# A change to a kernel

A Trainium2 kernel in raw Bass. Each change is traced through the code before it is run; then its result is given, and at the end why.

## The inputs

From the reference program:

~~~python
D_MODEL = 1024
BATCH = 1
SEQ = 128
DEPTH = 4
DEC_BATCH = 1
DEC_SEQ = 128
PAST_LEN = 128
GRID_W = 64
MIXER_KINDS = ('attn', 'mlstm', 'gla')
N_MIXERS = 3
EPS = 1e-6
ATT_HEADS = 16
ATT_KV_HEADS = 4
ATT_GROUP = ATT_HEADS // ATT_KV_HEADS
HEAD_DIM = D_MODEL // ATT_HEADS
WINDOW = 128
Q_BLOCK = 128
ROPE_BASE = 10000.0
MLSTM_HEADS = 8
MLSTM_DK = D_MODEL // MLSTM_HEADS
MLSTM_DV = 2 * D_MODEL // MLSTM_HEADS
MLSTM_CHUNK = 64
CONV_W = 3
GLA_HEADS = 4
GLA_DK = D_MODEL // 2 // GLA_HEADS
GLA_DV = D_MODEL // GLA_HEADS
GLA_GATE_RANK = 16
GLA_TAU = 16.0
GLA_CHUNK = 16
N_EXPERTS = 16
N_GROUPS = 4
EXPERTS_PER_GROUP = N_EXPERTS // N_GROUPS
TOP_K = 2
D_EXPERT = D_MODEL // 2
kernel_name = 'hybrid_dit_attn_mlstm_gla_moe_step'
~~~

The reference program's inputs, by name, type and shape:

~~~text
x_prompt: float32 [1, 128, 1024]
x_sample: float32 [1, 128, 1024]
cache_k_0: float32 [1, 128, 4, 64]
cache_v_0: float32 [1, 128, 4, 64]
state_mlstm_C_1: float32 [1, 2, 8, 256, 128]
state_mlstm_n_1: float32 [1, 2, 8, 128]
state_mlstm_m_1: float32 [1, 2, 8]
state_gla_S_2: float32 [1, 2, 4, 128, 256]
cache_k_3: float32 [1, 128, 4, 64]
cache_v_3: float32 [1, 128, 4, 64]
c: float32 [1, 1024]
c_ctx: float32 [1024]
w_mod: float32 [4, 1024, 6144]
b_mod: float32 [4, 6144]
norm1_g: float32 [4, 1024]
norm2_g: float32 [4, 1024]
final_g: float32 [1024]
router_w: float32 [1024, 16]
router_b: float32 [16]
moe_wg: float32 [4, 16, 1024, 512]
moe_wu: float32 [4, 16, 1024, 512]
moe_wd: float32 [4, 16, 512, 1024]
attn0_w_qkv: float32 [1024, 1536]
attn0_sink: float32 [16]
attn0_w_o: float32 [1024, 1024]
mlstm1_w_in: float32 [1024, 6176]
mlstm1_b_gates: float32 [32]
mlstm1_conv: float32 [3, 2048]
mlstm1_norm_g: float32 [2048]
mlstm1_w_out: float32 [2048, 1024]
gla2_w_in: float32 [1024, 3072]
gla2_w_a1: float32 [2, 1024, 16]
gla2_w_a2: float32 [2, 16, 512]
gla2_b_a: float32 [2, 512]
gla2_norm_g: float32 [1024]
gla2_w_out: float32 [1024, 1024]
attn3_w_qkv: float32 [1024, 1536]
attn3_sink: float32 [16]
attn3_w_o: float32 [1024, 1024]
~~~

## The kernel

This version passes the check below. Parts that the changes do not touch are left out, as marked.

~~~python
from contextlib import ExitStack
import numpy as np
import concourse.bass as bass
from concourse import mybir
F32 = mybir.dt.float32
I32 = mybir.dt.int32
BF16 = mybir.dt.bfloat16
ALU = mybir.AluOpType
ACT = mybir.ActivationFunctionType
AX = mybir.AxisListType
P = 128
D = 1024
T = 128
N2 = 2 * T
KD = D // P
DEPTH = 4
EPS = 1e-6
HEADS, KV, HD = 16, 4, 64
MH, MDK, MDV = 8, 128, 256
GH, GDK, GDV = 4, 128, 256
# ... lines 21 to 23 left out
NPAIR = NE // 2
RING = 6
# ... lines 26 to 29 left out
    cols, at = [], 0
# ... lines 31 to 40 left out
    half, nf = HD // 2, HD // 4
# ... lines 42 to 83 left out
def mod_parts(g):
    parts = []
# ... lines 86 to 89 left out
def mod_done(g):
    return sum(1 + len(part[4]) for h in range(g + 1) for part in mod_parts(h))
def plan_chunks():
    chunks = []
    mod = lambda l, lo, hi: [("mod", l, c) for c in range(lo, hi)]
    chunks += mod(0, 0, 4)
    chunks += [("qkv", 0, 2)] + mod(0, 4, 8) + [("qkv", 0, 0)] + mod(0, 8, 12) + [("qkv", 0, 1)] + mod(1, 0, 4)
    chunks += [("wo", 0, 0), ("wo", 0, 1)]
# ... lines 98 to 105 stand in the diff
            chunks += [("s0", 2, 0)] + [("gout", 2, c) for c in range(2)]
        if l == 3:
            chunks += [("qkv", 3, c) for c in (2, 0, 1)] + mod(3, 8, 12) + [("wo", 3, c) for c in range(2)]
        chunks += [(w, l, p + NPAIR * e) for p in range(NPAIR) for w in ("wg", "wu", "wd") for e in range(2)]
    return chunks
# ... lines 111 to 134 stand in the diff
    "vector_step": ["zero_rows", "prm", "a_ropek0", "l_abs", "l_rows", "l_ac", "g_sm", "g_am0", "g_am1", "g_am2", "g_at_sb0", "g_at_sb1", "g_rn0", "g_rn1",
                    "a_ropek3", "y_sum"],
    "scalar_step": ["cs", "l_gp_sb", "l_rowexp", "l_n_sb", "g_u_sb", "g_se", "g_gate", "g_root0", "g_root1", "y_sq0", "y_sq1", "y_sq2", "y_sq3", "y_root"],
}
def turned(m):
    return 2 * m if m else 1
# ... lines 141 to 148 left out
STEP = {name: (sem, i + 1) for sem, names in STEPS.items() for i, name in enumerate(names)}
def program(nc, I, O):
    with ExitStack() as ctx:
# ... lines 152 to 154 left out
        def S(name):
            name = STEP[name][0] if name in STEP else name
            if name not in sems:
                sems[name] = ctx.enter_context(nc.semaphore(name))
            return sems[name]
        PS = ctx.enter_context(nc.psum_tensor("PS", [P, 8, 512], F32))
        ring = sb("ring", [P, RING, 8, 512])
        CN = sb("consts", [P, NCONST])
        PRM = sb("prm", [P, NPR])
        X = sb("X", [P, KD, N2])
        HS = sb("HS", [P, 2, KD, N2])
        H, SQ = HS[:, 0], HS[:, 1]
# ... lines 167 to 174 left out
        M0 = sb("M0", [40, 2])
        EXI = sb("EXI", [1, 24], I32)
# ... lines 177 to 182 stand in the diff
        def shaped(v, shape):
            if len(shape) == 2:
# ... lines 185 to 190 left out
        def ar(at, *shape):
            n = int(np.prod(shape))
            assert at + n <= ARN, (at, shape)
            return shaped(arena[:, at:at + n], shape)
        def sq(at, *shape):
            return shaped(SQ[:, :, :].rearrange("p a b -> p (a b)")[:, at:at + int(np.prod(shape))], shape)
        def sm(at, *shape):
            return shaped(small[:, at:at + int(np.prod(shape))], shape)
# ... lines 199 to 201 left out
        def prm(name, n, off=0):
            return PRM[:, PR[name] + off:PR[name] + off + n]
        def bank(b, lo=0, hi=512):
            return PS[:, b, lo:hi]
# ... lines 206 to 208 left out
        def last(ap, n):
# ... lines 210 to 212 left out
        ident, ones = c_("ident"), c_("ones")
# ... lines 214 to 216 left out
        HT = ar(0, 2, 1024)
# ... lines 218 to 225 left out
        WB = ar(7424, 2, 2, SLOTS)
        RT = ar(7680, 1920)
# ... lines 228 to 234 stand in the diff
        KC = ar(4096, 256)
        VX = ar(4352, 3, KV, HD + 1)
# ... lines 237 to 243 left out
        mQK = ar(0, 16, N2)
# ... lines 245 to 253 stand in the diff
        mNL = sm(624, 1)
        mCOL = ar(17152, 6, 16)
        mSUM = ar(17248, 2, 16)
        mR = ar(17280, 2, 16)
        mSCR = ar(17312, 16)
        mNQ = ar(17328, 16)
# ... lines 260 to 266 stand in the diff
        mGP = sq(768, N2)
# ... lines 268 to 289 left out
        def serial(eng):
            count = {}
            def run(ins, sem):
                sem = STEP[sem][0] if sem in STEP else sem
                ins.then_inc(S(sem), 1)
                count[sem] = count.get(sem, 0) + 1
                eng.wait_ge(S(sem), count[sem])
            return run
        def wait(eng, sem, v):
            if not isinstance(v, int) or v > 0:
                eng.wait_ge(S(sem), v)
        def after(eng, name):
            eng.wait_ge(S(name), STEP[name][1])
        def landed(pe, n):
            pe.wait_ge(S(f"landed{SLOT[n]}"), 16 * LOADS[n])
            return slot_view(CHUNKS[n][0], SLOT[n])
        def slot_view(kind, slot):
            v = ROOM[slot]
            if kind in ("wd", ):
                return v.rearrange("p (k n) -> p k n", k=4)
            if kind == "c0":
                return v.rearrange("p (k n) -> p k n", k=32)
            if kind == "s0":
                return v[:, 0:2048].rearrange("p (k n) -> p k n", k=8)
            return v.rearrange("p (k n) -> p k n", k=8)
        def used(n):
            kind, l, c = CHUNKS[n]
            a = l // 3
            return {"mod": lambda: ("mod_rows", 12 * l + c + 1),
                    "qkv": lambda: ("a_kv", 2 * a + 2) if c == 2 else ("a_q", 16 * a + 8 * c + 7),
# ... lines 320 to 325 stand in the diff
                    "gout": lambda: ("g_y", 4 * c + 4),
                    "wg": lambda: ("up", 2 * (NPAIR * l + c % NPAIR) + 1),
                    "wu": lambda: ("up", 2 * (NPAIR * l + c % NPAIR) + 2),
                    "wd": lambda: ("down", 2 * (NPAIR * l + c % NPAIR) + 2)}[kind]()
        def src_of(kind, l, c):
            def cols(w, j, r=0):
# ... lines 332 to 351 left out
        def expert_weights(kind, l, e, order="(p k)"):
# ... lines 353 to 358 left out
        @block.sync
# ... lines 360 to 365 stand in the diff
                    wait(sp, *used(BEHIND[n]))
                sp.dma_start(slot_view(kind, SLOT[n]), src_of(kind, l, c)).then_inc(S(f"landed{SLOT[n]}"), 16)
            n = 0
            for l in range(DEPTH):
# ... lines 370 to 372 left out
                def early():
                    if l == 1:
                        sp.wait_ge(S("l_hn"), 16)
# ... lines 376 to 395 left out
                with sp.If(nx > 0):
                    for j in range(3):
                        wait(sp, *used(n - RING - SPARE + j))
                    with sp.Fori(0, nx) as i:
                        e = sp.value_load(EXI[0:1, bass.ds(i, 1)], min_val=0, max_val=NE - 1)
                        sp.wait_ge(S("x_down"), before + i)
                        for j, w in enumerate(("wg", "wu", "wd")):
                            sp.dma_start(slot_view(w, SLOT[n - RING - SPARE + j]), expert_weights(w, l, e, "(k p)" if w == "wd" else "(p k)")).then_inc(S(f"x_landed{j}"), 16)
# ... lines 404 to 448 left out
        def _(act):
            run = serial(act)
            A = nc.scalar.activation
            def load(dst, src, sem):
                act.dma_start(dst, src).then_inc(S(sem), 16)
# ... lines 454 to 476 left out
            def mods(g):
                act.wait_ge(S("mod_rows"), ORDER.index(MODS[g][-1]) + 1)
                run(A(MP[g], bank(7), ACT.Copy), "mod_sb")
# ... lines 480 to 493 left out
            def attention(a, l):
# ... lines 495 to 510 left out
                def probs(m):
# ... lines 512 to 514 left out
                    wait(act, "a_p", 8 * a + m - 1)
# ... lines 516 to 520 left out
                def turned_probs(m):
                    act.wait_ge(S("a_pt"), 16 * a + turned(m))
                    wait(act, "a_pv", 8 * a + m)
# ... lines 524 to 544 left out
            def mlstm():
# ... lines 546 to 550 left out
                run(A(E, E, ACT.Ln, bias=1.0), "l_ln")
# ... lines 552 to 563 stand in the diff
                    if i == 7:
# ... lines 565 to 613 stand in the diff
                        run(A(mJ, mZ[s][:, h], ACT.Square, accum_out=mSS[:, s, h:h + 1]), "scalar")
                def state(h):
                    act.wait_ge(S("l_c"), h + 1)
                    wait(act, f"out_C{h % 2}", 32 * (h // 2))
# ... lines 618 to 620 left out
                def root(half):
                    run(A(mRT[:, :, 4 * half:4 * half + 4], mSS[:, :, 4 * half:4 * half + 4], ACT.Sqrt, bias=c_("eps"), scale=1.0 / MDV), "l_root")
                def scaled(half):
# ... lines 624 to 656 stand in the diff
                act.wait_ge(S("out"), 64)
# ... lines 658 to 660 left out
                for j in range(2):
                    act.wait_ge(S(f"out_C{j}"), 16 * MH)
            def gla():
                after(act, "g_u")
                run(A(gU, PS[0:64, 4, 0:N2], ACT.Copy), "g_u_sb")
                def qk(m):
                    act.wait_ge(S("g_qk"), m + 1)
                    dst = (gQ if m < 4 else gK)[:, 2 * (m % 4):2 * (m % 4) + 2]
                    run(A(dst, bank(m % 4, 0, N2).rearrange("p (s t) -> p s t", s=2), ACT.Copy,
                          scale=GDK ** -0.5 if m < 4 else 1.0), "g_qk_sb")
# ... lines 671 to 708 left out
                def root(half):
                    run(A(gRT[:, :, 2 * half:2 * half + 2], gSS[:, :, 2 * half:2 * half + 2], ACT.Sqrt, bias=c_("eps"), scale=1.0 / GDV), f"g_root{half}")
                def scaled(half):
                    after(act, f"g_rn{half}")
                    for s in range(2):
                        run(A(gZ[:, s, 2 * half], bank(2 * half, GDV * s, GDV * s + GDV), ACT.Copy, scale=gRN[:, s, 2 * half:2 * half + 1]), "g_za")
# ... lines 715 to 787 left out
        def _(pe):
            mm, tp = pe.matmul, pe.transpose
            def group(out, pairs, sem=None, first=True, final=True):
                pairs = list(pairs)
                for i, (a, b) in enumerate(pairs):
                    ins = mm(out, a, b, start=first and i == 0, stop=final and i == len(pairs) - 1)
                if sem:
                    ins.then_inc(S(sem), 1)
                return ins
            def tile(w, m):
                return [w[:, k, P * m:P * m + P] for k in range(KD)]
# ... lines 799 to 828 left out
                ins.then_inc(S("mod_cols"), 1)
# ... lines 830 to 837 stand in the diff
                for _ in range(n):
# ... lines 839 to 842 left out
            def attention(a, l):
# ... lines 844 to 865 left out
                def scores(m):
                    pe.wait_ge(S("a_rope"), 8 * a + m + 1)
                    wait(pe, "a_p", 8 * a + m - 1)
                    for j in range(2):
                        b, p0 = 2 * (m % 2) + j, HD * j
                        mm(bank(b, 0, T), QT[p0:p0 + HD, m, 0:T], KDUP[p0:p0 + HD, m // 2, 0], start=True, stop=True)
                        ins = mm(bank(b, T, 3 * T), QT[p0:p0 + HD, m, T:N2], KDUP[p0:p0 + HD, m // 2, 1:3].rearrange("p a b -> p (a b)"), start=True, stop=True)
                    ins.then_inc(S("a_s"), 1)
# ... lines 874 to 943 left out
                pe.wait_ge(S("mod"), mod_done(l + 1))
# ... lines 945 to 950 left out
            def out_proj(sem, base, n0, src, r, begun=0):
                for c in range(2):
                    w = landed(pe, n0 + c)
                    for m in range(4 * c, 4 * c + 4):
# ... lines 955 to 957 left out
                        group(bank(m % 4, 0, N2), list(zip(tile(w, m % 4), [src[:, k] for k in range(KD)]))[k0:], sem, first=(k0 == 0))
            def mlstm():
# ... lines 960 to 965 left out
                def gates():
                    after(pe, "l_gp_sb")
# ... lines 968 to 973 stand in the diff
                        wait(pe, "l_raw", m - 3)
# ... lines 975 to 1097 stand in the diff
                    for r in range(2):
                        w = landed(pe, POS["mout", 1, (c, r)])
                        for m in range(4):
                            if r == 0:
                                if c:
# ... lines 1103 to 1110 stand in the diff
                            if r:
                                ins.then_inc(S("l_y"), 1)
# ... lines 1113 to 1123 left out
            def gla():
# ... lines 1125 to 1129 left out
                def qk(c):
                    w = landed(pe, POS["gin", 2, c])
                    for m in range(4):
                        wait(pe, "g_qk_sb", 4 * c + m - 3)
# ... lines 1134 to 1421 left out
        def _(v):
# ... lines 1423 to 1427 left out
            run(v.tensor_copy(PRM[:, :], bank(4, 0, NPR)), "prm")
# ... lines 1429 to 1434 left out
            def mods(g):
                v.wait_ge(S("mod_cols"), g + 1)
                n = len(MODS[g])
                rows = bank(7, 0, 8 * n).rearrange("p (j c s) -> p c j s", j=4, s=2)
                for l, lo, hi, at, scales in mod_parts(g):
                    m = MC[:, l % 2].rearrange("p (c j s) -> p c j s", j=4, s=2)[:, lo:hi]
                    bias = prm("bm", 4 * (hi - lo), 48 * l + 4 * lo).rearrange("p (c j) -> p c j", j=4)
# ... lines 1442 to 1445 left out
            def norm(n, l=None, vec=None):
                v.wait_ge(S("x"), KD * (n + 1))
                v.wait_ge(S("root"), n + 1)
                def xn(k):
                    tt(H[:, k], X[:, k], RS[:, 1], ALU.mult).then_inc(S("xn"), 1)
# ... lines 1451 to 1455 left out
                for k in range(KD):
                    if n and k + 1 < KD:
                        xn(k + 1)
                    if l is not None:
# ... lines 1460 to 1466 stand in the diff
                    stt(X[:, m, T:N2], y[:, T:N2], mod_col(l, vec, m, 1), X[:, m, T:N2], ALU.mult, ALU.add).then_inc(S("x"), 1)
            def attention(a, l):
# ... lines 1469 to 1479 left out
                def maxima(m):
# ... lines 1481 to 1485 left out
                    wait(v, "a_exp", 5 * (8 * a + m))
                    run(tt(ASD, sk, AM2, ALU.subtract), "dve")
                    run(ts(ANM[:, m % 2], AM2, -1.0, None, ALU.mult), "a_neg")
                def turned_probs(m):
                    v.wait_ge(S("a_pt"), 16 * a + turned(m))
                    wait(v, "a_pv", 8 * a + m)
# ... lines 1492 to 1520 left out
            def mlstm():
# ... lines 1522 to 1532 left out
                def both(dst, src, init, op1, ones_=ones):
                    for d in range(2):
                        for s in range(2):
                            rows = slice(32 * d, 32 * d + 8)
# ... lines 1537 to 1546 left out
                for d in range(2):
                    t = T - 1 if d == 0 else 0
# ... lines 1549 to 1554 stand in the diff
                    y3 = mQK[:, m].rearrange("p (s t) -> p s t", s=2)
                    w = [prm("conv", 1, 16 * j + m) for j in range(3)]
# ... lines 1557 to 1571 stand in the diff
                    for s in range(2):
                        w = mW[:, s, d, 4 * hg:4 * hg + 4]
                        run(stt(w, w, 1.0, mid(c_(("ge", "le")[d]), 4), ALU.min, ALU.mult), "dve")
                def weights(hg):
                    for s in range(2):
                        v.wait_ge(S("l_st"), 2 * hg + s + 1)
                        for d in range(2):
# ... lines 1579 to 1585 stand in the diff
                    both_s = [t.rearrange("p s (d h) -> p s d h", d=2)[:, :, :, 4 * hg:4 * hg + 4] for t in (mSUM, mR, mCOL[:, 2:4])]
# ... lines 1587 to 1592 left out
                def join(hg):
                    for s in range(2):
                        for h in range(4 * hg, 4 * hg + 4):
# ... lines 1596 to 1602 stand in the diff
                    run(stt(mZ[1][:, h], bank(b + 1, MDV, 2 * MDV), mSCR[:, 8 + h:9 + h], mZ[1][:, h], ALU.mult, ALU.add), "dve")
                    run(tt(mZ[1][:, h], mZ[1][:, h], bank(b, MDV, 2 * MDV), ALU.add), "l_z1")
                def scale(half):
                    v.wait_ge(S("l_root"), half + 1)
                    run(v.reciprocal(mRN[:, :, 4 * half:4 * half + 4], mRT[:, :, 4 * half:4 * half + 4]), "l_rn")
                    for h in range(4 * half, 4 * half + 4):
                        run(ts(mZ[1][:, h], mZ[1][:, h], mRN[:, 1, h:h + 1], None, ALU.mult), "l_zs1")
# ... lines 1610 to 1635 stand in the diff
                for d in range(2):
# ... lines 1637 to 1653 left out
                def diff(i):
                    d, blk, lo, hi = gla_block(i)
# ... lines 1656 to 1663 left out
                for i in range(2 * NB):
                    if i + 1 < 2 * NB:
                        diff(i + 1)
                    d, blk, lo, hi = gla_block(i)
                    wait(v, "g_a", NB if i == NB else i - 1)
# ... lines 1669 to 1701 left out
                def scaled(half):
                    h = 2 * half + 1
                    after(v, f"g_root{half}")
                    run(v.reciprocal(gRN[:, :, 2 * half:2 * half + 2], gRT[:, :, 2 * half:2 * half + 2]), f"g_rn{half}")
                    for s in range(2):
                        run(ts(gZ[:, s, h], bank(h, GDV * s, GDV * s + GDV), gRN[:, s, h:h + 1], None, ALU.mult), "g_zv")
# ... lines 1708 to 1881 left out
OUTS = [("y_prompt", (1, T, D)), ("y_sample", (1, T, D)), ("cache_k_0", (1, T, KV, HD)), ("cache_v_0", (1, T, KV, HD)),
# ... lines 1883 to 1891 left out
    O = {k: nc.dram_tensor(f"out_{k}", s, F32, kind="ExternalOutput").ap() for k, s in OUTS}
# ... lines 1893 to 1895 left out
~~~

## The check

Each version is built for the chip and then run in the instruction-level simulator with its race detector on. The run must end, and the outputs must be finite and agree with the reference within bounds. A version can fail by a data race, a semaphore race, a deadlock, NaN or inf, wrong values, a read of memory that it has not written, or a refusal by the build. The simulator fills memory that was never written with NaN and refuses most reads of bytes that still belong to an earlier tile.

## Change 1, to the kernel above

~~~diff
--- before.py
+++ after.py
@@ -98,8 +98,9 @@
     for l in range(DEPTH):
         if l == 1:
             for c in range(12):
+                chunks += {4: [("c0", 1, 0)], 8: [("mz", 1, 0)]}.get(c, [])
                 chunks += [("min", 1, c)] + ([("mod", *u) for u in MODS[2][2 * c:2 * c + 2]] if c < 8 else [])
-            chunks += [("c0", 1, 0)] + [("mout", 1, (c, r)) for c in range(2) for r in range(2)]
+            chunks += [("mout", 1, (c, r)) for c in range(2) for r in range(2)]
         if l == 2:
             for c in range(6):
                 chunks += [("gin", 2, c)] + [("mod", *u) for u in MODS[3][GMODS[c]:GMODS[c + 1]]]
@@ -111,24 +112,32 @@
 CHUNKS = plan_chunks()
 POS = {chunk: n for n, chunk in enumerate(CHUNKS)}
 SPARE = 3
+HELD = {("mout", 1, (0, 0)): ("c0", 1, 0), ("mout", 1, (0, 1)): ("mz", 1, 0)}
 def plan_slots():
-    slot, behind, count, last, loads, ring = [], [], [], {}, {}, 0
+    slot, behind, count, last, loads, ring, held = [], [], [], {}, {}, 0, {}
     for n, (kind, l, _) in enumerate(CHUNKS):
         q = n - POS["wg", l, 0] if kind in ("wg", "wu", "wd") else None
         if q is not None and q < SPARE:
             at = RING + q
         elif q is not None and q >= RING + SPARE:
             at = slot[n - RING - SPARE]
+        elif CHUNKS[n] in HELD:
+            at = held.pop(HELD[CHUNKS[n]])
         else:
+            while ring % RING in held.values():
+                ring += 1
             at, ring = ring % RING, ring + 1
+        if CHUNKS[n] in HELD.values():
+            held[CHUNKS[n]] = at
         slot.append(at)
         behind.append(last.get(at))
-        loads[at] = loads.get(at, 0) + 1
+        loads[at] = loads.get(at, 0) + (kind != "mz")
         count.append(loads[at])
         last[at] = n
     return slot, behind, count
 SLOT, BEHIND, LOADS = plan_slots()
 WARM = (4, 4, 3, 1)
+PRESUM = (1, 5, 7)
 STEPS = {
     "tensor_step": ["prmT", "a_rotk0", "a_dup0", "l_gp", "l_g", "l_at", "l_kt", "l_n",
                     "g_u", "g_at0", "g_at1", "a_rotk3", "a_dup3"],
@@ -177,6 +186,7 @@
         IDX = sb("IDX", [P, NPAIR], I32)
         TID = sb("TID", [P, 2], BF16)
         HR = nc.dram_tensor("token_rows", (N2, D), F32).ap()
+        GR = nc.dram_tensor("gate_rows", (2 * MH, N2), F32).ap()
         small = sb("small", [P, 640])
         ARN = 17800
         arena = sb("arena", [P, ARN])
@@ -228,7 +238,7 @@
         ROOM = [ring[:, r].rearrange("p a b -> p (a b)") for r in range(RING)] + [arena[:, 9608 + 4096 * e:13704 + 4096 * e] for e in range(2)] + [HS[:, :].rearrange("p a b c -> p (a b c)")]
         FG = ROOM[0][:, 0:D]
         YSS, YR = sm(0, 2, 2), sm(8, 2)
-        MP = [ar(8000, 512), ar(8000, 512), ar(12288, 512), sq(1536, 512), ar(8000, 512)]
+        MP = [ar(8000, 512), ar(8000, 512), ar(8192, 512), sq(1536, 512), ar(8000, 512)]
         QT = ar(0, 8, N2)
         KR = ar(2048, 2, N2)
         KDUP = ar(2560, KV, 3, T)
@@ -245,9 +255,10 @@
         mKW = ar(2048, MH, 2, T)
         mV = ar(4096, 2, 2048)
         mO = ar(8192, 16, N2)
-        mW = ar(12288, 2, 2, MH, T)
+        mBC = ar(12288, 2, MH * 2 * T)
+        mW = arena[:, 12288:16384].rearrange("p (d h s t) -> p s d h t", d=2, h=MH, s=2)
         mRM = ar(16384, 3, N2)
-        mHN = [mQK[:, m] for m in range(8)] + [ar(6144, 8, N2)[:, m] for m in range(8)]
+        mHN = [sq(0, 8, N2)[:, m] for m in range(8)] + [ar(6144, 8, N2)[:, m] for m in range(8)]
         mRAW = sq(0, 4, N2)
         mROW = sq(1024, 4, N2)
         mSC, mEM = sm(0, N2), sm(256, N2)
@@ -260,7 +271,8 @@
         mSS = ar(17344, 2, MH)
         mRT = ar(17360, 2, MH)
         mRN = ar(17376, 2, MH)
-        mZ = [HS[:, s].rearrange("p a b -> p (a b)").rearrange("p (h n) -> p h n", h=MH) for s in range(2)]
+        MZ = POS["mz", 1, 0]
+        mZ = [ROOM[SLOT[MZ]][:, MH * MDV * s:MH * MDV * (s + 1)].rearrange("p (h n) -> p h n", h=MH) for s in range(2)]
         mCO = [RS[:, :, :].rearrange("p a b -> p (a b)").rearrange("p (j d k) -> p j d k", j=2, d=2), sm(0, 2, 2, T)]
         mJ = WGT[:, 0:256]
         mWG = WGT[:, 0:256].rearrange("p (k n) -> p k n", k=KD)
@@ -320,6 +332,7 @@
                     "wo": lambda: ("a_y", 8 * a + 4 * c + 4),
                     "min": lambda: [("l_qk", 4 * c + 4), ("l_v", 2 * c - 6), ("l_o", 4 * c - 28)][c // 4],
                     "c0": lambda: ("l_h", MH),
+                    "mz": lambda: ("l_zt", MH),
                     "mout": lambda: ("l_y", 4 * c[0] + 4) if c[1] else ("l_y0", c[0] + 1),
                     "gin": lambda: ("g_qk", 4 * c + 4) if c < 2 else ("g_v", 2 * c - 2) if c < 4 else ("g_r", 4 * c - 12),
                     "s0": lambda: ("g_o", GH),
@@ -360,6 +373,8 @@
         def _(sp):
             def load(n):
                 kind, l, c = CHUNKS[n]
+                if kind == "mz":
+                    return
                 if n == 1:
                     sp.wait_ge(S("load_p"), 16 * 11)
                 if BEHIND[n] is not None:
@@ -552,12 +567,45 @@
                 def silu(m):
                     act.wait_ge(S("l_conv"), m + 1)
                     run(A(mQK[:, m], mQK[:, m], ACT.Silu), "l_qk_sb")
+                def row_exps():
+                    after(act, "l_rows")
+                    for d in range(2):
+                        load(GR[MH * d:MH * d + MH], mROW[32 * d:32 * d + MH, 0], "l_row_copy")
+                    run(A(mSC[0:40], mRM[0:40, 2], ACT.Exp, scale=-1.0), "scalar")
+                    run(A(mEM[0:40], mRM[0:40, 1], ACT.Exp, scale=-1.0), "scalar")
+                    run(A(mROW[0:40, 2, 0:T], mROW[0:40, 0, 0:T], ACT.Exp, bias=mNL[0:40]), "l_rowexp")
+                    for d in range(2):
+                        t = T - 1 if d == 0 else 0
+                        load(O["m"][0, d].rearrange("(h o) -> h o", o=1), mRM[32 * d:32 * d + 8, 1, t:t + 1], "out")
+                def row_spread():
+                    act.wait_ge(S("l_row_copy"), 32)
+                    for d in range(2):
+                        load(mBC[:, d], GR[MH * d:MH * d + MH].rearrange("h t -> (h t)").partition_broadcast(P), "l_row_copy")
                 for m in range(16):
                     act.wait_ge(S("l_qk"), m + 1)
                     wait(act, "l_conv", m - 3)
                     run(A(mRAW[:, m % 4], bank(m % 4, 0, N2), ACT.Copy), "l_raw")
+                    if m == 2:
+                        row_exps()
+                    if m == 4:
+                        row_spread()
                     if m >= 2:
                         silu(m - 2)
+                def keys_turned(u):
+                    c0 = slot_view("c0", SLOT[POS["c0", 1, 0]])
+                    act.wait_ge(S("l_c0t"), u + 1)
+                    run(A(c0[:, 4 * u:4 * u + 4], bank(u % 4).rearrange("p (a b) -> p a b", a=4), ACT.Copy), "l_c0")
+                def decays(q):
+                    hg, d = q // 2, q % 2
+                    for j in range(4):
+                        c = 8 * d + 4 * hg + j
+                        for s in range(2):
+                            run(A(mW[:, s, d, 4 * hg + j], mW[:, s, d, 4 * hg + j], ACT.Exp, bias=mCOL[:, s, c:c + 1]), "l_w")
+                def lead(hg):
+                    act.wait_ge(S("l_r"), hg + 1)
+                    for s in range(2):
+                        for h in range(4 * hg, 4 * hg + 4):
+                            run(A(mW[:, s, 0, h], mW[:, s, 0, h], ACT.Copy, scale=mR[:, s, h:h + 1]), "l_pf")
                 for i in range(8):
                     act.wait_ge(S("l_v"), i + 1)
                     run(A(mV[:, i % 2, 512 * (i // 2):512 * (i // 2) + 512], bank(4 + i % 2), ACT.Copy), "l_v_sb")
@@ -565,49 +613,27 @@
                         mods(2)
                     if i < 2:
                         silu(14 + i)
-                after(act, "l_rows")
-                run(A(mSC[0:40], mRM[0:40, 2], ACT.Exp, scale=-1.0), "scalar")
-                run(A(mEM[0:40], mRM[0:40, 1], ACT.Exp, scale=-1.0), "scalar")
-                run(A(mROW[0:40, 2, 0:T], mROW[0:40, 0, 0:T], ACT.Exp, bias=mNL[0:40]), "l_rowexp")
-                for d in range(2):
-                    t = T - 1 if d == 0 else 0
-                    load(O["m"][0, d].rearrange("(h o) -> h o", o=1), mRM[32 * d:32 * d + 8, 1, t:t + 1], "out")
-                c0 = slot_view("c0", SLOT[POS["c0", 1, 0]])
-                def lead(hg, parts=(0, 1)):
-                    act.wait_ge(S("l_r"), hg + 1)
-                    for s in parts:
-                        for h in range(4 * hg, 4 * hg + 4):
-                            run(A(mW[:, s, 0, h], mW[:, s, 0, h], ACT.Copy, scale=mR[:, s, h:h + 1]), "l_pf")
-                after(act, "l_ac")
-                for q in range(4):
-                    hg, d = q // 2, q % 2
-                    if q == 3:
-                        lead(0)
-                    act.wait_ge(S("l_mb"), q + 1)
-                    for j in range(4):
-                        c = 8 * d + 4 * hg + j
-                        for s in range(2):
-                            rows = bank(4 + 2 * (q % 2) + j // 2, N2 * (j % 2) + T * s, N2 * (j % 2) + T * s + T)
-                            run(A(mW[:, s, d, 4 * hg + j], rows, ACT.Exp, bias=mCOL[:, s, c:c + 1]), "l_w")
-                    for m in range(4 * q, 4 * q + 4):
-                        act.wait_ge(S("l_o"), m + 1)
-                        run(A(mO[:, m], bank(m % 2, 0, N2), ACT.Sigmoid), "l_o_sb")
-                        if q in (1, 2):
-                            u = m - 4
-                            act.wait_ge(S("l_c0t"), u + 1)
-                            run(A(c0[:, 4 * u:4 * u + 4], bank(2 + u % 2).rearrange("p (a b) -> p a b", a=4), ACT.Copy), "l_c0")
-                        if m == 13:
-                            act.wait_ge(S("l_st"), 4)
-                            after(act, "l_kt")
-                            for h in range(MH):
-                                for e in range(2):
-                                    run(A(mKW[:, h, e], bank(2 + h // 4, T * (h % 4), T * (h % 4) + T), ACT.Copy, scale=mCOL[:, 5, 8 * e + h:8 * e + h + 1]), "l_kw")
+                        for u in range(4 * i, 4 * i + 4):
+                            keys_turned(u)
+                    if i in (2, 3):
+                        if i == 2:
+                            after(act, "l_ac")
+                            act.wait_ge(S("l_row_copy"), 64)
+                        decays(2 * i - 4)
+                        decays(2 * i - 3)
+                    if i in (6, 7):
+                        lead(i - 6)
                 def turned(u):
                     act.wait_ge(S("l_pt"), u + 1)
-                    run(A(mW[:, u % 2, 1, 4 * (u // 2):4 * (u // 2) + 4], bank((6, 7, 4, 5)[u]).rearrange("p (j t) -> p j t", j=4), ACT.Copy), "l_pt_sb")
+                    run(A(mW[:, u % 2, 1, 4 * (u // 2):4 * (u // 2) + 4], bank(u).rearrange("p (j t) -> p j t", j=4), ACT.Copy), "l_pt_sb")
+                def key_weights():
+                    after(act, "l_kt")
+                    for h in range(MH):
+                        for e in range(2):
+                            run(A(mKW[:, h, e], bank(6 + h // 4, T * (h % 4), T * (h % 4) + T), ACT.Copy, scale=mCOL[:, 5, 8 * e + h:8 * e + h + 1]), "l_kw")
                 def first(h):
                     act.wait_ge(S("l_h"), h + 1)
-                    run(A(mZ[1][:, h], bank((1, 3, 7)[h % 3], 0, MDV), ACT.Copy, scale=mSCR[:, h:h + 1]), "l_z1a")
+                    run(A(mZ[1][:, h], bank(2 * (h % 2) + 1, 0, MDV), ACT.Copy, scale=mSCR[:, h:h + 1]), "l_z1a")
                 def second(h):
                     act.wait_ge(S("l_z1"), h + 1)
                     for s in range(2):
@@ -624,33 +650,23 @@
                     act.wait_ge(S("l_rn"), half + 1)
                     for h in range(4 * half, 4 * half + 4):
                         run(A(mZ[0][:, h], mZ[0][:, h], ACT.Copy, scale=mRN[:, 0, h:h + 1]), "l_zs0")
-                turned(0)
-                turned(1)
-                lead(1, (0,))
-                first(0)
-                lead(1, (1,))
-                first(1)
-                first(2)
-                second(0)
-                first(3)
-                run(A(sm(636, 1)[0:1], eps1, ACT.Sqrt), "scalar")
-                turned(2)
-                turned(3)
-                second(1)
-                first(4)
-                second(2)
-                first(5)
-                second(3)
-                root(0)
-                first(6)
-                scaled(0)
-                second(4)
-                first(7)
-                second(5)
-                second(6)
-                second(7)
-                root(1)
-                scaled(1)
+                wait(act, *used(BEHIND[MZ]))
+                for m in range(16):
+                    if m < 2:
+                        turned(2 * m)
+                        turned(2 * m + 1)
+                    act.wait_ge(S("l_o"), m + 1)
+                    run(A(mO[:, m], bank(4 + m % 2, 0, N2), ACT.Sigmoid), "l_o_sb")
+                    if m == 1:
+                        key_weights()
+                    if 2 <= m < 10:
+                        first(m - 2)
+                    if 3 <= m < 11:
+                        second(m - 3)
+                    if m in (6, 10):
+                        root(m // 4 - 1)
+                    if m in (7, 11):
+                        scaled(m // 4 - 1)
                 for h in range(MH):
                     state(h)
                 after(act, "l_n")
@@ -830,8 +846,11 @@
             def sumsq(n):
                 if n:
                     pe.wait_ge(S("mod"), mod_done((n + 1) // 2))
-                for k in range(KD):
+                parts = (0, 6, 7) if n in PRESUM else range(KD)
+                for k in parts:
                     pe.wait_ge(S("sq"), KD * n + k + 1)
+                    if n in PRESUM and k == 0:
+                        pe.wait_ge(S("x"), KD * (n + 1))
                     ins = mm(bank(7 if n else 5, 0, N2), ones, SQ[:, k], start=(k == 0), stop=(k == KD - 1))
                 ins.then_inc(S("sumsq"), 1)
             def warm(n):
@@ -968,6 +987,32 @@
                     for g in range(2):
                         ins = mm(PS[0:40, 5, N2 * g:N2 * g + N2], c_("foldg")[:, 40 * g:40 * g + 40], mGP, start=True, stop=True)
                     ins.then_inc(S("l_g"), 1)
+                def columns():
+                    rows = [mRM[0:40, 0, 0:T], mRM[0:40, 0, T:N2], mEM[0:40, 0:T], mEM[0:40, T:N2], mSC[0:40, T:N2], mROW[0:40, 2, 0:T]]
+                    after(pe, "l_rows")
+                    after(pe, "l_rowexp")
+                    for i, row in enumerate(rows):
+                        tp(bank(6, 40 * i, 40 * i + 40), row, ident[0:40, 0:40])
+                    pe.wait_ge(S("l_qk_sb"), MH)
+                    for h in range(MH):
+                        ins = mm(bank(6, 256 + 2 * h, 258 + 2 * h), mQK[:, h, T:N2], prm("n0", 16).rearrange("p (d h) -> p d h", d=2)[:, :, h], start=True, stop=True)
+                    ins.then_inc(S("l_at"), 1)
+                def scores(hg):
+                    pe.wait_ge(S("l_qk_sb"), 16)
+                    pe.wait_ge(S("l_c0"), MH)
+                    for s in range(2):
+                        for j in range(4):
+                            h = 4 * hg + j
+                            ins = mm(bank(2 * hg + s, T * j, T * j + T), mQK[:, h, T * s:T * s + T], mQK[:, 8 + h, T * s:T * s + T], start=True, stop=True)
+                        ins.then_inc(S("l_st"), 1)
+                c0 = slot_view("c0", SLOT[POS["c0", 1, 0]])
+                def turn_c0(lo, hi):
+                    landed(pe, POS["c0", 1, 0])
+                    for u in range(lo, hi):
+                        wait(pe, "l_c0", u - 3)
+                        for j in range(4):
+                            ins = tp(bank(u % 4, P * j, P * j + P), c0[:, 4 * u + j], ident)
+                        ins.then_inc(S("l_c0t"), 1)
                 for c in range(4):
                     w = landed(pe, POS["min", 1, c])
                     for m in range(4 * c, 4 * c + 4):
@@ -975,123 +1020,82 @@
                         group(bank(m % 4, 0, N2), zip(tile(w, m % 4), [H[:, k] for k in range(KD)]), "l_qk")
                         if m == 0:
                             gates()
-                        if m == 3:
-                            after(pe, "l_abs")
+                        if m == 11:
+                            columns()
                     mod_run(2, 2 * c, 2 * c + 2)
+                after(pe, "l_abs")
+                pe.wait_ge(S("l_raw"), 16)
                 for c in range(4):
                     w = landed(pe, POS["min", 1, 4 + c])
                     for s in range(2):
                         i = 2 * c + s
                         wait(pe, "l_v_sb", i - 1)
                         group(bank(4 + i % 2), [(H[:, k, T * s:T * s + T], w[:, k]) for k in range(KD)], "l_v")
+                        if c == 0:
+                            turn_c0(4 * s, 4 * s + 4)
                     mod_run(2, 8 + 2 * c, 10 + 2 * c)
+                    if c == 1:
+                        scores(0)
+                        scores(1)
                 mod_cols(2)
-                def spread(out, r, rows):
-                    return mm(out, ident[0:40, r:r + 1].broadcast_to([40, P]), rows, start=True, stop=True)
-                def columns():
-                    rows = [mRM[0:40, 0, 0:T], mRM[0:40, 0, T:N2], mEM[0:40, 0:T], mEM[0:40, T:N2], mSC[0:40, T:N2], mROW[0:40, 2, 0:T]]
-                    after(pe, "l_rowexp")
-                    for i, row in enumerate(rows):
-                        tp(bank(6, 40 * i, 40 * i + 40), row, ident[0:40, 0:40])
-                    for h in range(MH):
-                        ins = mm(bank(6, 256 + 2 * h, 258 + 2 * h), mQK[:, h, T:N2], prm("n0", 16).rearrange("p (d h) -> p d h", d=2)[:, :, h], start=True, stop=True)
-                    ins.then_inc(S("l_at"), 1)
-                def scores(hg):
-                    pe.wait_ge(S("l_w"), 16 + 8 * hg)
-                    for s in range(2):
-                        for j in range(4):
-                            h = 4 * hg + j
-                            ins = mm(bank((6, 4)[hg] + s, T * j, T * j + T), mQK[:, h, T * s:T * s + T], mQK[:, 8 + h, T * s:T * s + T], start=True, stop=True)
-                        ins.then_inc(S("l_st"), 1)
-                after(pe, "l_rows")
-                pe.wait_ge(S("l_raw"), 16)
-                pe.wait_ge(S("l_qk_sb"), 16)
-                pe.wait_ge(S("l_v_sb"), 8)
-                pe.wait_ge(S("mod"), mod_done(2))
-                c0 = None
-                for q in range(4):
-                    hg, d = q // 2, q % 2
-                    if q == 1:
-                        after(pe, "l_ac")
-                    if q == 2:
-                        pe.wait_ge(S("l_w"), 8)
-                    if q == 3:
-                        pe.wait_ge(S("l_at_w"), 16)
-                    for j in range(4):
-                        b = 4 + 2 * (q % 2) + j // 2
-                        ins = spread(bank(b, N2 * (j % 2), N2 * (j % 2) + N2), 32 * d + 4 * hg + j, mROW[0:40, 0])
-                    ins.then_inc(S("l_mb"), 1)
-                    w = landed(pe, POS["min", 1, 8 + q])
-                    for m in range(4 * q, 4 * q + 4):
-                        wait(pe, "l_o_sb", m - 1)
-                        group(bank(m % 2, 0, N2), zip(tile(w, m % 4), [H[:, k] for k in range(KD)]), "l_o")
-                        if m == 0:
-                            columns()
-                        if m == 9:
-                            scores(0)
-                        if m == 12:
-                            scores(1)
-                        if m == 13:
-                            pe.wait_ge(S("l_c0"), 8)
-                            for h in range(MH):
-                                ins = tp(bank(2 + h // 4, T * (h % 4), T * (h % 4) + T), mQK[:, 8 + h, 0:T], ident)
-                            ins.then_inc(S("l_kt"), 1)
-                        if q in (1, 2):
-                            u = m - 4
-                            c0 = c0 or landed(pe, POS["c0", 1, 0])
-                            wait(pe, "l_c0", u - 1)
-                            for j in range(4):
-                                ins = tp(bank(2 + u % 2, P * j, P * j + P), c0[:, 4 * u + j], ident)
-                            ins.then_inc(S("l_c0t"), 1)
                 def turn(u):
-                    b, hg, s = (6, 7, 4, 5)[u], u // 2, u % 2
+                    hg, s = u // 2, u % 2
                     pe.wait_ge(S("l_pc"), 4 * u + 4)
                     for j in range(4):
-                        ins = tp(bank(b, T * j, T * j + T), mW[:, s, 0, 4 * hg + j], ident)
+                        ins = tp(bank(u, T * j, T * j + T), mW[:, s, 0, 4 * hg + j], ident)
                     ins.then_inc(S("l_pt"), 1)
+                def turn_k():
+                    pe.wait_ge(S("mod"), mod_done(2))
+                    after(pe, "l_ac")
+                    for h in range(MH):
+                        ins = tp(bank(6 + h // 4, T * (h % 4), T * (h % 4) + T), mQK[:, 8 + h, 0:T], ident)
+                    ins.then_inc(S("l_kt"), 1)
                 def head(h):
-                    pe.wait_ge(S("l_pt_sb"), 2 * (h // 4) + 2)
-                    if h < 2:
-                        pe.wait_ge(S("l_o_sb"), 16)
-                        pe.wait_ge(S("l_kw"), 16)
-                    else:
-                        wait(pe, "l_z1", h - 2)
-                        wait(pe, "l_z1a", h - 2)
-                    b = (0, 2, 6)[h % 3]
+                    pe.wait_ge(S("l_pt_sb"), 4)
+                    wait(pe, "l_z1", h - 1)
+                    wait(pe, "l_z1a", h - 1)
+                    b = 2 * (h % 2)
                     for s in range(2):
                         mm(bank(b, MDV * s, MDV * s + MDV), mW[:, s, 1, h], mV[:, s, MDV * h:MDV * h + MDV], start=True, stop=True)
                     for d in range(2):
                         ins = mm(bank(b + 1, MDV * d, MDV * d + MDV), mQK[:, h, T:N2], c0[:, 16 * d + 2 * h:16 * d + 2 * h + 2].rearrange("p a b -> p (a b)"), start=True, stop=True)
                     ins.then_inc(S("l_h"), 1)
                 def state(h):
+                    if h < 2:
+                        pe.wait_ge(S("l_o_sb"), 16)
                     wait(pe, "l_c_sb", h - 3)
                     for j in range(2):
                         at = MDV * h + P * j
                         ins = mm(bank(4 + h % 4, N2 * j, N2 * j + N2), mV[:, 0, at:at + P], mKW[:, h].rearrange("p a b -> p (a b)"), start=True, stop=True)
                     ins.then_inc(S("l_c"), 1)
-                def turn_z(half):
-                    for u in range(4):
-                        if half:
-                            pe.wait_ge(S("l_hn"), 2 * u + 2)
-                        h = 4 * half + u
+                def turn_z(lo, hi):
+                    pe.wait_ge(S("l_kw"), 16)
+                    for h in range(lo, hi):
+                        wait(pe, "l_hn", 2 * h - 2)
                         pe.wait_ge(S("l_zs0"), h + 1)
                         pe.wait_ge(S("l_zs1"), h + 1)
                         for j in range(2):
                             for s in range(2):
-                                ins = tp(bank(4 + u, N2 * j + T * s, N2 * j + T * s + T), mZ[s][:, h, P * j:P * j + P], ident)
+                                ins = tp(bank(6 + h % 2, N2 * j + T * s, N2 * j + T * s + T), mZ[s][:, h, P * j:P * j + P], ident)
                         ins.then_inc(S("l_zt"), 1)
-                pe.wait_ge(S("l_w"), 32)
+                pe.wait_ge(S("l_v_sb"), 8)
                 turn(0)
                 turn(1)
-                for h in range(4):
-                    head(h)
-                turn(2)
-                turn(3)
-                for h in range(4, MH):
-                    head(h)
-                pe.wait_ge(S("l_z1"), 6)
-                pe.wait_ge(S("l_z1a"), 6)
-                turn_z(0)
+                for m in range(16):
+                    if m % 4 == 0:
+                        w = landed(pe, POS["min", 1, 8 + m // 4])
+                    wait(pe, "l_o_sb", m - 1)
+                    group(bank(4 + m % 2, 0, N2), zip(tile(w, m % 4), [H[:, k] for k in range(KD)]), "l_o")
+                    if m == 0:
+                        turn(2)
+                        turn(3)
+                    if m == 1:
+                        turn_k()
+                    if 2 <= m < 10:
+                        head(m - 2)
+                    if m in (10, 12, 14, 15):
+                        u = {10: 0, 12: 2, 14: 4, 15: 6}[m]
+                        turn_z(u, u + 2)
                 pe.wait_ge(S("l_z1"), MH)
                 pe.wait_ge(S("l_z1a"), MH)
                 for c in range(2):
@@ -1103,8 +1107,6 @@
                                     pe.wait_ge(S("x"), KD * 3 + m + 1)
                                 elif m == 0:
                                     pe.wait_ge(S("l_hn"), 8)
-                                elif m == 2:
-                                    turn_z(1)
                             elif m == 0:
                                 pe.wait_ge(S("l_hn"), 16)
                             ins = group(bank(m, 0, N2), zip(tile(w, m), mHN[8 * r:8 * r + 8]), None, first=(r == 0), final=(r == 1))
@@ -1460,7 +1462,11 @@
                         v.wait_ge(S("xn"), KD * n + k + 1)
                         ts(H[:, k, T:N2], H[:, k, T:N2], mod_col(l, vec + 1, k, 1), mod_col(l, vec, k, 1), ALU.mult, ALU.add).then_inc(S("h1"), 1)
             def residual(sem, base, l, vec, src, each=1):
+                n = 2 * l + 1
                 for m in range(KD):
+                    if each == 1 and n in PRESUM and m >= 3:
+                        v.wait_ge(S("sq"), KD * n + m - 1)
+                        run(tt(SQ[:, 0], SQ[:, 0], SQ[:, m - 2], ALU.add), "dve")
                     v.wait_ge(S(sem), base + m // each + 1)
                     y = src(m)
                     stt(X[:, m, 0:T], y[:, 0:T], mod_col(l, vec, m, 0), X[:, m, 0:T], ALU.mult, ALU.add)
@@ -1549,6 +1555,15 @@
                     run(ts(mNL[32 * d:32 * d + 8], mRM[32 * d:32 * d + 8, 0, t:t + 1], -1.0, None, ALU.mult), "dve")
                 for s in range(2):
                     run(ts(mRM[0:40, 2, T * s:T * s + T], mRM[0:40, 0, T * s:T * s + T], M0[:, s:s + 1], None, ALU.subtract), "dve" if s == 0 else "l_rows")
+                def columns():
+                    after(v, "l_at")
+                    cols = bank(6, 0, 240).rearrange("p (i r) -> p i r", i=6)
+                    for d in range(2):
+                        at, to = slice(32 * d, 32 * d + 8), slice(8 * d, 8 * d + 8)
+                        run(ts(mCOL[:, 0:2, to], cols[:, 0:2, at], -1.0, None, ALU.mult), "dve")
+                        run(v.tensor_copy(mCOL[:, 2:5, to], cols[:, 2:5, at]), "dve")
+                        run(ts(mCOL[:, 5, to], cols[:, 5, at], MDK ** -0.5, None, ALU.mult), "dve")
+                    run(tt(mNQ.rearrange("p (d h) -> p d h", d=2), bank(6, 256, 272).rearrange("p (h d) -> p d h", d=2), mCOL[:, 4].rearrange("p (d h) -> p d h", d=2), ALU.mult), "l_ac")
                 for m in range(16):
                     v.wait_ge(S("l_raw"), m + 1)
                     x3 = mRAW[:, m % 4].rearrange("p (s t) -> p s t", s=2)
@@ -1557,15 +1572,8 @@
                     run(ts(y3, x3, w[1], None, ALU.mult), "dve")
                     run(stt(y3[:, :, 1:T], x3[:, :, 0:T - 1], w[0], y3[:, :, 1:T], ALU.mult, ALU.add), "dve")
                     run(stt(y3[:, :, 0:T - 1], x3[:, :, 1:T], w[2], y3[:, :, 0:T - 1], ALU.mult, ALU.add), "l_conv")
-                mods(2)
-                after(v, "l_at")
-                cols = bank(6, 0, 240).rearrange("p (i r) -> p i r", i=6)
-                for d in range(2):
-                    at, to = slice(32 * d, 32 * d + 8), slice(8 * d, 8 * d + 8)
-                    run(ts(mCOL[:, 0:2, to], cols[:, 0:2, at], -1.0, None, ALU.mult), "dve")
-                    run(v.tensor_copy(mCOL[:, 2:5, to], cols[:, 2:5, at]), "dve")
-                    run(ts(mCOL[:, 5, to], cols[:, 5, at], MDK ** -0.5, None, ALU.mult), "dve")
-                run(tt(mNQ.rearrange("p (d h) -> p d h", d=2), bank(6, 256, 272).rearrange("p (h d) -> p d h", d=2), mCOL[:, 4].rearrange("p (d h) -> p d h", d=2), ALU.mult), "l_ac")
+                    if m == 12:
+                        columns()
                 def masks(q):
                     hg, d = q // 2, q % 2
                     v.wait_ge(S("l_w"), 8 * (q + 1))
@@ -1579,7 +1587,7 @@
                             for j in range(4):
                                 h = 4 * hg + j
                                 w = mW[:, s, d, h]
-                                run(stt(w, bank((6, 4)[hg] + s, T * j, T * j + T), MDK ** -0.5, w, ALU.mult, ALU.mult, accum_out=mSUM[:, s, 8 * d + h:8 * d + h + 1]), "l_at_w")
+                                run(stt(w, bank(2 * hg + s, T * j, T * j + T), MDK ** -0.5, w, ALU.mult, ALU.mult, accum_out=mSUM[:, s, 8 * d + h:8 * d + h + 1]), "l_at_w")
                     def part(t):
                         return t.rearrange("p (d h) -> p d h", d=2)[:, :, 4 * hg:4 * hg + 4]
                     run(tt(part(mSUM[:, 1]), part(mSUM[:, 1]), part(mNQ), ALU.add), "dve")
@@ -1596,7 +1604,7 @@
                             v.wait_ge(S("l_pf"), 8 * hg + 4 * s + h - 4 * hg + 1)
                             run(stt(mW[:, s, 0, h], mW[:, s, 1, h], mR[:, s, 8 + h:9 + h], mW[:, s, 0, h], ALU.mult, ALU.add), "l_pc")
                 def hidden(h):
-                    b = (0, 2, 6)[h % 3]
+                    b = 2 * (h % 2)
                     v.wait_ge(S("l_h"), h + 1)
                     run(v.tensor_copy(mZ[0][:, h], bank(b, 0, MDV)), "dve")
                     v.wait_ge(S("l_z1a"), h + 1)
@@ -1610,26 +1618,24 @@
                 def gated(half):
                     for m in range(8 * half, 8 * half + 8):
                         v.wait_ge(S("l_zt"), m // 2 + 1)
-                        run(stt(mHN[m], bank(4 + m // 2 % 4, N2 * (m % 2), N2 * (m % 2) + N2), prm("mg", 1, m), mO[:, m], ALU.mult, ALU.mult), "l_hn")
+                        v.wait_ge(S("l_o_sb"), m + 1)
+                        run(stt(mHN[m], bank(6 + m // 2 % 2, N2 * (m % 2), N2 * (m % 2) + N2), prm("mg", 1, m), mO[:, m], ALU.mult, ALU.mult), "l_hn")
                 masks(0)
                 masks(1)
                 weights(0)
                 masks(2)
-                join(0)
                 masks(3)
                 weights(1)
-                hidden(0)
+                join(0)
                 join(1)
-                hidden(1)
-                hidden(2)
-                hidden(3)
-                hidden(4)
-                hidden(5)
+                mods(2)
+                for h in range(5):
+                    hidden(h)
                 scale(0)
-                hidden(6)
-                hidden(7)
+                for h in range(5, MH):
+                    hidden(h)
+                scale(1)
                 gated(0)
-                scale(1)
                 gated(1)
                 residual("l_y", 0, 1, 2, lambda m: bank(m % 4, 0, N2))
             def gla():
~~~

### Trace

1. Diff in order.
- Chunks: `c0` moves ahead of `min` 4. A pseudo chunk `mz` stands ahead of `min` 8.
- `HELD`/`plan_slots`: held slots are skipped, and `mz` is not counted in `LOADS`.
- `PRESUM = (1, 5, 7)`, new DRAM `GR`, and `MP[2]` at arena 8192.
- `mW` is relaid as (d h s t) over `mBC`, `mHN[0:8]` goes to SQ, and `mZ` goes to a ring slot.
- SP skips `mz`.
- ACT: row exps and a DRAM row broadcast early (`l_row_copy`), then key turning, decays and lead inside the V loop, with a new O loop.
- PE: `sumsq` takes partial terms. Columns, scores, `c0` turning, turn, head and `turn_z` are re-placed on banks 0-3 and 6/7.
- DVE: residual pre-adds, `columns()` at m == 12, new order of the tail.

2. Slots. Layer 0 takes 21 ring entries plus 6 expert ones, so ring = 27 at `min` 0. Four triples give 27..38. `c0` is at 39, slot 3, held. The c=4 triple takes slots 4, 5, 0; c=5 takes 1, 2, then 3 is skipped and 4 taken; c=6 takes 5, 0, 1; c=7 takes 2, 4, 5. `mz` is at 54, slot 0. `min` 8..11 take 1, 2, 4, 5. The first `mout` pops slot 3, the second slot 0; `mout (1,0)` takes 60 % 6 = 0 and `(1,1)` slot 1.
`loads[at] ... + (kind != "mz")` keeps the landed count right for slot 0. SP waits `l_h` 8 for slot 3, `l_zt` 8 for slot 0, then `l_y` 4. None of these needs a later load: `min` 8..11 precede them. No cycle.

3. Who clears slot 0 before `mZ` is written? `BEHIND[MZ]` is the first mod chunk of c=6. ACT has `wait(act, *used(BEHIND[MZ]))`. DVE writes `mZ[0]` only after `l_h`, raised by matmuls that PE issues after those of the mod run; the TensorE page of the Trainium skill says matmuls complete in program order. Room: 2 × 2048 floats in a 4096-float slot. Closed.

4. Row broadcast. `row_exps` waits `l_rows`, then two DMAs put rows 32*d+h of `mROW[.., 0]` into rows d*8+h of `GR`; `row_spread` waits 32, the full total of both, before reading `GR`, and the wait for 64 stands before `decays`. The DMA page's warning about two DMAs sharing a semaphore concerns partial totals; here each wait takes the whole sum issued so far. Layout: offset d*2048 + h*256 + s*128 + t in `mBC` equals "(d h s t)". The values match the earlier spread rows.

5. Could that broadcast overwrite live arena 12288..16383? Its former tenants are layer 0's expert weights, read by PE before the `l_qk` matmuls that ACT has waited on. `MP[2]` at 8192..8703 is clear of `mV` (4096..8191), and shares `mO[:, 0:2]`; ACT writes `mO[:, 0]` after `l_o` 1, issued after `mod_cols(2)` has read `MP[2]`.

6. Columns. PE at m == 11 waits `l_rowexp` (ACT m=2) and `l_qk_sb` 8, given by `silu(7)` at ACT m=9, which needs `l_conv` 8. DVE waits `l_at` only after conv 12. ACT m=15 needs `l_conv` 12, already raised. No cycle. The step orders in `STEPS` (l_abs, l_rows, l_ac; l_at, l_kt) still hold. `after(pe, "l_abs")` moved, but still precedes the V groups on banks 4/5.

7. V loop. PE i=0: `l_v` 1, `turn_c0(0,4)` on banks 0-3 after `l_raw` 16. At i=1, u=4 waits `l_c0` 1, raised by ACT at i=0. `scores` wait `l_qk_sb` 16 and `l_c0` 8, both done by ACT i=1; outputs on banks 0..3. ACT i=2,3 raise `l_w` to 32; DVE weights give `l_r` 1 and 2; ACT i=6,7 lead. PE i=7 needs `l_v_sb` 6, i.e. ACT i=5, ahead of any lead. `mod_cols(2)` gets its `mod_sb` at ACT i=7, ahead of `lead(1)`. Every wait is met.

8. Turn and heads. `turn(u)` waits `l_pc` 4u+4; joins come after both weights, so the score banks are read by then. Head banks 0-3 are reused after `l_pt_sb` 4. `wait(pe, "l_z1", h - 1)` for head(2) requires hidden(0) done, the last reader of banks 0 and 1. ACT reads b+1 while DVE copies b: different banks, and DVE waits `l_z1a` before reading b+1.

9. O loop by hand. ACT m=0: turned 0,1. m=1: turned 2,3 (PE turns them after O group 0), then `key_weights`, whose `turn_k` waits `mod` and `l_ac`; DVE reaches `mods(2)` after join(1), which needs no PE step past `mod_cols`. m=2: first(0) with head(0). m=6: second(3), root(0). m=7: scaled(0) needs `l_rn` 1, from scale(0) after hidden(4), i.e. first(4) at m=6. m=10: second(7) and root(1), then scale(1), then gated(0).
PE m=12: `turn_z(2,4)` needs `l_hn` 2 and 4, from `l_zt` 1, 2 at m=10. m=14: h=5 needs `l_hn` 8. m=15: h=7 needs 12, hence `l_zt` 6. It runs out without a circle. Banks 6/7 are freed first by `l_kw` 16.

10. `mKW` (2048..4095) overlies `mQK[:, 8:16]`. The writes follow `l_kt`, after scores and `turn_k` on PE; heads read only `mQK[:, 0:8]`. `mHN[8:]` overlies `mV[:, 1]`: written after `l_zt` 5, past all heads. `state` reads `mV[:, 0]` and waits `l_o_sb` 16 for banks 4/5; the `l_hn` 16 wait earlier on PE covers 6/7.

11. Riskiest: `mHN[m]` is now exactly `SQ[:, m]`. For c=1, r=0 PE reads all eight after `x` ≥ 25, while the squares for n=3 overwrite `SQ[:, 0]`, plausibly from that same `x`. What holds the squaring back? If ACT squares, it must first pass `state(h)` with `act.wait_ge(S("l_c"), h + 1)`. PE's calls of `state` are not in the printed part; they stand in the lines left out of the `mout` loop, and the last four follow the groups of c=1, r=0. So `l_c` 8 comes after every `mout` matmul that reads `mHN[0:8]`, and ACT's squares come later still. The squaring lines are left out; an `mm` on PE reading SQ is safe if the squarer is ACT.
The same chain explains why 3 is absent from `PRESUM`: DVE waiting `sq` there would block PE.

12. `PRESUM`. At residual m=3..7, DVE waits `sq` ≥ 8n+m-1 and adds `SQ[:, m-2]`, i.e. tiles 1..5, into tile 0. PE sums 0, 6, 7, tile 0 after `x` ≥ 8(n+1), which follows the last add since `run` waits. start at k=0, stop at k=7 are both hit. Does ACT reach its squares for n = 1, 5, 7 before the residual ends? The per-tile `sq` count suggests it. The tails of attention and GLA are left out; no printed line holds ACT there.

13. Stale inputs elsewhere: `mROW`, `mGP` and `mRAW` in SQ are all consumed before gated(0). H stays whole through the O groups, since `mZ` left HS.

14. Weighing. No printed line yields a fault. The riskiest new access is the `SQ` overlay of `mHN`, closed by the `l_c` wait in ACT's `state`. Remaining doubt lies in the unprinted squaring lines and in a possible deadlock of the `PRESUM` waits in GLA. A pass is expected.

Verdict before the run: it passes the check (chance of passing: 77 in 100).

### Result

The version passed the check.

## Why change 1 passed

A near version deadlocked:

~~~text
DeadlockException: Deadlock detected!
simulate(): machine quiescent with 46 timeline(s) still parked — deadlock:
  core 0 I-10771: parked on SemWait { wait: SyncWait { sync_type: semaphore, id: 242, ant_name: Some("l_st"), wait_mode: sem_ge_imm, wait_value: Some(1), wait_reg: None }, receive_overhead_ns: 7 }
  core 0 I-1827: parked on SemWait { wait: SyncWait { sync_type: semaphore, id: 126, ant_name: Some("l_v"), wait_mode: sem_ge_imm, wait_value: Some(5), wait_reg: None }, receive_overhead_ns: 8 }
  core 0 I-282: parked on SemWait { wait: SyncWait { sync_type: semaphore, id: 125, ant_name: Some("l_h"), wait_mode: sem_ge_imm, wait_value: Some(8), wait_reg: None }, receive_overhead_ns: 0 }
[cut]
~~~

From that version to this one:

~~~diff
--- before.py
+++ after.py
@@ -113,6 +113,7 @@
 POS = {chunk: n for n, chunk in enumerate(CHUNKS)}
 SPARE = 3
+HELD = {("mout", 1, (0, 0)): ("c0", 1, 0), ("mout", 1, (0, 1)): ("mz", 1, 0)}
 def plan_slots():
-    slot, behind, count, last, loads, ring = [], [], [], {}, {}, 0
+    slot, behind, count, last, loads, ring, held = [], [], [], {}, {}, 0, {}
     for n, (kind, l, _) in enumerate(CHUNKS):
         q = n - POS["wg", l, 0] if kind in ("wg", "wu", "wd") else None
@@ -121,6 +122,12 @@
         elif q is not None and q >= RING + SPARE:
             at = slot[n - RING - SPARE]
+        elif CHUNKS[n] in HELD:
+            at = held.pop(HELD[CHUNKS[n]])
         else:
+            while ring % RING in held.values():
+                ring += 1
             at, ring = ring % RING, ring + 1
+        if CHUNKS[n] in HELD.values():
+            held[CHUNKS[n]] = at
         slot.append(at)
         behind.append(last.get(at))
~~~

It could most easily have broken in the ring slots. `c0` now loads before `min` 4 and is read until head 7, so its slot must stay free of later chunks. `while ring % RING in held.values()` does that.

The near version lacks this line and `HELD`. There `c0` is ring entry 39, slot 3, and the triple of c=4 takes 4, 5, 0. The triple of c=5 then takes 1, 2, 3, so its second `mod` chunk lies behind `c0`. SP waits `used` of `c0`, `("l_h", MH)`: the parked `l_h` 8.

PE needs that chunk in `mod_run(2, 8 + 2 * c, 10 + 2 * c)` at c == 1, after raising `l_v` to 4 and before `scores(0)`. The parked `l_v` 5 (likely ACT) and `l_st` 1 (likely DVE, in `weights`) follow. `l_h` comes from `head`, later on PE, so the circle closes. The body of `mod_run` is not printed, but all three waits fit.

In this version slot 3 is skipped. The next chunk there is `("mout", 1, (0, 0))`, whose wait for `l_h` 8 no head depends on. The rule comes from the code: a load that waits on a buffer's last reader must not precede, on SP's queue, a load that this reader needs.

The trace in hindsight. The forecast was right. Step 2 decided it: "3 is skipped and 4 taken" is the point where the near version stops, and its slots recount exactly, through 60 and 61 for the last two `mout` chunks. Step 7's `l_v` and `l_c0` counts hold as well.

Step 11 rests on left-out lines: the squaring code and PE's calls of `state`. Step 12 likewise rests on the unprinted tails of attention and GLA. The pass settles both doubts for the simulator: no race on the `mHN` overlay of `SQ`, and no deadlock in the `PRESUM` waits. On a chip they are not run.

Step 14 ranked the `SQ` overlay as riskiest; the near run shows that the held slot was at least as fragile.

To carry over. When a long-lived buffer is loaded earlier into a rotating ring, number the slots by hand until the ring returns to it. Check that no load queued behind the buffer's release is needed by the work that produces that release.
